# A change to a kernel

A Trainium2 kernel in raw Bass. Each change is traced through the code before it is run; then its result is given, and at the end why.

## The inputs

From the reference program:

~~~python
D_MODEL = 1024
BATCH = 1
SEQ = 1024
DEPTH = 2
EPS_RMS = 1e-6
EPS_LN = 1e-5
CONV_K = 4
CHUNK = 128
SSD_HEADS = 16
SSD_HEAD_DIM = 64
D_SSD = SSD_HEADS * SSD_HEAD_DIM
SSD_GROUPS = 2
SSD_STATE = 64
XBC = D_SSD + 2 * SSD_GROUPS * SSD_STATE
SGU_GROUPS = 8
SGU_CH = 128
D_SGU = SGU_GROUPS * SGU_CH
IN_COLS = D_SSD + XBC + SSD_HEADS + 2 * D_SGU
MIX_OUT = D_SSD + D_SGU
LRU_WIDTH = D_MODEL
LRU_HEADS = 8
LRU_BW = LRU_WIDTH // LRU_HEADS
LRU_C = 8.0
MOE_GROUPS = 4
EXPERTS_PER_GROUP = 8
N_EXPERTS = MOE_GROUPS * EXPERTS_PER_GROUP
TOP_K = 2
D_EXPERT = 512
DISPATCH_BLOCK = 128
N_EVEN = (DEPTH + 1) // 2
N_ODD = DEPTH // 2
kernel_name = "hybrid_ssd_sgu_rglru_hmoe"
~~~

The reference program's inputs, by name, type and shape:

~~~text
x: float32 [1, 1024, 1024]
norm_mix: float32 [2, 1024]
norm_ffn: float32 [2, 1024]
norm_final: float32 [1024]
ev_w_in: float32 [1, 1024, 4368]
ev_conv_w: float32 [1, 4, 1280]
ev_conv_b: float32 [1, 1280]
ev_dt_bias: float32 [1, 16]
ev_a_log: float32 [1, 16]
ev_d_skip: float32 [1, 16]
ev_ssd_norm: float32 [1, 1024]
ev_ln_v_g: float32 [1, 1024]
ev_ln_v_b: float32 [1, 1024]
ev_spatial_w: float32 [1, 8, 128, 128]
ev_spatial_b: float32 [1, 8, 128]
ev_w_out: float32 [1, 2048, 1024]
od_w_in: float32 [1, 1024, 2048]
od_conv_w: float32 [1, 4, 1024]
od_conv_b: float32 [1, 1024]
od_w_a: float32 [1, 8, 128, 128]
od_b_a: float32 [1, 1024]
od_w_i: float32 [1, 8, 128, 128]
od_b_i: float32 [1, 1024]
od_lam: float32 [1, 1024]
od_w_out: float32 [1, 1024, 1024]
moe_w_group: float32 [2, 1024, 4]
moe_b_group: float32 [2, 4]
moe_w_expert: float32 [2, 1024, 32]
moe_b_expert: float32 [2, 32]
moe_w1: float32 [2, 32, 1024, 512]
moe_w3: float32 [2, 32, 1024, 512]
moe_w2: float32 [2, 32, 512, 1024]
~~~

## The kernel

This version passes the check below. Parts that the changes do not touch are left out, as marked.

~~~python
from contextlib import ExitStack
import numpy as np
import concourse.bass as bass
from concourse import mybir
F32 = mybir.dt.float32
F32R = mybir.dt.float32r
BF16 = mybir.dt.bfloat16
I32 = mybir.dt.int32
U32 = mybir.dt.uint32
ALU = mybir.AluOpType
ACT = mybir.ActivationFunctionType
AX = mybir.AxisListType.X
P = 128
T = 1024
D = 1024
MT = T // P
KD = D // P
H = 16
HP = 64
SG = 2
NS = 64
NG = 8
CONVK = 4
XBC0, DT0, U0, V0 = 1024, 2304, 2320, 3344
XTILES = 10
NE, EG, GE = 32, 4, 8
F = 512
# ... lines 28 to 35 stand in the diff
    [("ev_w_in", 0, V0, 512), ("ev_w_in", 0, V0 + 512, 512),
     ("ev_w_in", 0, U0, 512), ("ev_w_in", 0, U0 + 512, 512),
     ("ev_w_in", 0, 0, 512), ("ev_w_in", 0, 512, 512),
     ("ev_w_in", 0, XBC0 + 1024, 272), ("ev_w_in", 0, XBC0, 512), ("ev_w_in", 0, XBC0 + 512, 512),
     ("ev_w_out", 0, 0, 512), ("ev_w_out", 0, 512, 512),
     ("ev_w_out", 1024, 0, 512), ("ev_w_out", 1024, 512, 512)]
    + [("od_w_in", 0, c, 512) for c in (0, 512, 1024, 1536)]
    + [("od_w_out", 0, 0, 512), ("od_w_out", 0, 512, 512)]
)
S_V, S_U, S_Z, S_X2, S_X0, S_A, S_B, S_I, S_O = 0, 2, 4, 6, 7, 9, 11, 13, 17
N_SL0 = 13
CV_CW, CV_CB, CV_SB = 0, 40, 50
CV_OW, CV_OB, CV_BA, CV_BI, CV_LAM, CV_N = 58, 90, 98, 106, 114, 122
NORM_MIX0, LN_G, LN_B, SSD_NORM, NORM_FFN0, NORM_MIX1, NORM_FFN1, NORM_FINAL = range(8)
# ... lines 50 to 52 left out
    def add(self, ins):
        self.n += 1
        ins.then_inc(self.sem, 1)
    def wait(self):
        self.eng.wait_ge(self.sem, self.n)
    def step(self, ins):
        self.add(ins)
        self.wait()
def trunk(nc, A, out):
    with ExitStack() as ctx:
# ... lines 63 to 69 left out
        def at(name, shape, dtype, offset):
            return nc.alloc_sbuf_tensor_at(name, shape, dtype, offset=offset)
# ... lines 72 to 77 left out
        r_v = region(32768)
        ATH = at("act_t_hi", [P, KD, T], F32R, r_at)
        ATL = at("act_t_lo", [P, KD, T], F32R, r_at + 32768)
# ... lines 81 to 83 left out
        V = at("wide", [P, MT, D], F32, r_v)
        SP1, SP2 = (V[:, i, D - P:] for i in range(2))
        MRAW = [at(f"moe_raw{i}", [P, 4, 512], F32,
                   r_raw + 8192 * i if i < 2 else r_at + 8192 * (i - 2) if i < 10 else r_v + 8192 * (i - 10))
                for i in range(12)]
        XTH = at("moe_xt_hi", [P, KD, P], F32R, r_v + 16384)
        XTL = at("moe_xt_lo", [P, KD, P], F32R, r_v + 20480)
        GTH = at("moe_gt_hi", [P, 4, P], F32R, r_v + 24576)
        GTL = at("moe_gt_lo", [P, 4, P], F32R, r_v + 26624)
        SIL = at("moe_silu", [P, F], F32, r_v + 28672)
        GAT = at("moe_gated", [P, F], F32, r_v + 30720)
        CX = [at(f"comb_x{i}", [P, D], F32, r_v + 4096 * i) for i in range(4)]
        CY = [at(f"comb_y{i}", [P, 2, D], F32, r_v + 16384 + 8192 * i) for i in range(2)]
        XD = at("ssd_xd", [P, H, HP], F32, r_whi)
        XDD = at("ssd_xdd", [P, H, HP], F32, r_whi + 4096)
        EX = [at(f"ssd_e{i}", [P, 4, P], F32, r_whi + 8192 + 2048 * i) for i in range(2)]
        STATE = at("ssd_state", [P, 8, HP], F32, r_whi + 12288)
        BM = at("ssd_b", [P, P], F32, r_whi + 14336)
        ZS = [at(f"ssd_z{i}", [P, D], F32, r_wlo + 4096 * i) for i in range(2)]
        YT = at("ssd_t", [P, H, HP], F32, r_wlo + 8192)
        YS = at("ssd_y", [P, H, HP], F32, r_wlo + 12288)
        def small(name, shape, dtype=F32):
            n = int(np.prod(shape[1:])) * (2 if dtype == BF16 else 4)
            return at(name, shape, dtype, region(n))
        CONST = small("const", [P, CONST_W])
# ... lines 109 to 116 stand in the diff
        HROW = small("head_rows", [P, 3, H])
        RB = small("router_bias", [P, 2, EG + NE])
        WR = small("router_w", [P, KD, EG + NE])
        GAM = [small(f"gain{i}", [P, D]) for i in range(2)]
        SS = small("ss", [P, 56])
        MS = small("ms", [P, 56])
        RSTD = small("rstd", [P, 56])
        GATE = small("gates", [P, MT, 2])
        VPOS = small("ovf_pos", [P, MT, 2])
        IDXA = small("block_rows", [P, 2, NE], I32)
        CUR = [small(f"cur_idx{i}", [P, 1], I32) for i in range(2)]
        CURY = [small(f"cur_row{i}", [P, 1], I32) for i in range(2)]
        REGS = small("ovf_table", [P, 16], I32)
        r_s = region(0)
        s_room = nc.sbuf_usable_end - r_s
        plans = {}
        def scratch(plan, name, shape, dtype=F32):
            n = (int(np.prod(shape[1:])) * 4 + 31) // 32 * 32
            o = plans.get(plan, 0)
            plans[plan] = o + n
            assert plans[plan] <= s_room, (plan, name, plans[plan], s_room)
            return at(f"{plan}_{name}", shape, dtype, r_s + o)
        XTILE = [scratch("norm", f"x{i}", [P, D]) for i in range(2)]
        HTILE = [scratch("norm", f"h{i}", [P, D]) for i in range(2)]
        UT = [scratch("uz", f"t{i}", [P, 512]) for i in range(2)]
        BNS = scratch("uz", "bn", [P, 2, 6])
        MV = scratch("uz", "mv", [P, MT, 2])
        WSP = scratch("uz", "spatial", [P, NG, P])
        WSPT = scratch("uz", "spatial_t", [P, NG, P])
        BCT = [scratch("ssd", n, [P, T]) for n in ("bt", "ct")]
        DT = scratch("ssd", "dt", [P, MT, H])
        ADT = scratch("ssd", "adt", [P, MT, H])
        CACC = [scratch("ssd", f"conv{i}", [P, T]) for i in range(2)]
# ... lines 150 to 155 left out
        NCL = at("ssd_ncl", [P, MT, H], F32, o_c + 2560)
        RES = [scratch("moe", f"res{i}", [P, 512]) for i in range(2)]
        HM = [scratch("moe", f"h{i}", [P, D]) for i in range(2)]
        HTF = scratch("moe", "ht", [P, KD, P])
        LOG = scratch("moe", "logits", [P, MT, EG + NE])
        G8 = scratch("route", "g8", [P, MT, 8])
        GV = scratch("route", "gv", [P, MT, 8])
        GI = scratch("route", "gi", [P, MT, 8], U32)
        EV = scratch("route", "ev", [P, MT, 8])
        EI = scratch("route", "ei", [P, MT, 8], U32)
        GIF = scratch("route", "gif", [P, MT, 1])
        EIF = scratch("route", "eif", [P, MT, 2])
        GM = scratch("route", "gmask", [P, MT, EG])
        EL = scratch("route", "el", [P, MT, NE])
# ... lines 170 to 176 stand in the diff
        DEN = scratch("route", "den", [P, MT, 4])
        assert plans["route"] <= plans["moe"] - MT * 36 * 4
        PH = at("route_ph", [P, 4, P], F32, r_v)
        NOV = at("route_nov", [P, 3, NE], F32, r_v + 2048)
        CMP = at("route_cmp", [P, NE, 7], F32, r_v + 4096)
        CMS = at("route_cms", [P, OVF, NE], F32, r_v + 8192)
        ESL = at("route_esl", [P, 16], F32, r_v + 12288)
        XG = [scratch("loop", f"xg{i}", [P, D]) for i in range(2)]
        YSB = [scratch("loop", f"y{i}", [P, D]) for i in range(2)]
        XRC = [scratch("lru", "xr", [P, T]), GAM[1]]
        RGA, RGI, RGT = (scratch("lru", n, [P, T]) for n in ("a", "i", "t"))
        LW = GAM[0][:].rearrange("p (s w j) -> p s w j", s=4, w=2)
        LSP = scratch("lru", "sp", [P, 4, 8])
        HN = [scratch("comb", f"h{i}", [P, D]) for i in range(2)]
        OHB = at("ovf_onehot", [P, 2 * MT, P], F32, r_v)
        OXG = at("ovf_xg", [P, D], F32, r_v + 8192)
        OXT = at("ovf_xt", [P, KD, P], F32, r_v + 12288)
        OSIL = at("ovf_silu", [P, F], F32, r_v + 16384)
# ... lines 195 to 200 stand in the diff
        YG = nc.dram_tensor("scratch_ysgu", [T, D], F32).ap()
# ... lines 202 to 208 stand in the diff
        dve_ch, act_ch, pool_ch = sem("dve_chain"), sem("act_chain"), sem("pool_chain")
        dve_loop = [sem("ovf_pos_set0"), sem("ovf_pos_set1")]
        raw_in = [sem(f"raw_in{i}") for i in range(12)]
        w_hi_done, w_lo_done, pass_done = sem("w_hi_done"), sem("w_lo_done"), sem("pass_done")
        step_mm, step_use = sem("step_products"), sem("step_consumed")
        n_sq, n_ms, n_rstd, n_h = sem("norm_sq"), sem("norm_ms"), sem("norm_rstd"), sem("norm_h")
        n_tr, n_hi, n_lo = sem("tile_turned"), sem("turned_hi"), sem("turned_lo")
        x_in = [sem("x_in0"), sem("x_in1")]
        tile_st = [sem("tile_stored0"), sem("tile_stored1")]
        z_st = [sem("z_stored0"), sem("z_stored1")]
        z_in = [sem("z_in0"), sem("z_in1")]
        res_in = [sem("residual_in0"), sem("residual_in1")]
        a_tok, d_tok, p_tok, g_tok = sem("act_step"), sem("dve_step"), sem("pe_step"), sem("pool_step")
        h_st, xm_st = [sem("h_stored0"), sem("h_stored1")], sem("xmid_stored")
# ... lines 223 to 227 left out
        y_st = [sem("y_stored0"), sem("y_stored1")]
        xg_in = [sem("xg_in0"), sem("xg_in1")]
        cur_set, row_set, pool_go = sem("cur_idx_set"), sem("cur_row_set"), sem("pool_go")
        o_raw, o_xg, o_yst, o_v, o_a, o_p = ([sem(f"ovf_{n}{i}") for i in range(2)]
# ... lines 232 to 255 left out
        def dve_mean(dve, q):
            dve.wait_ge(n_sq, sq_index(q))
            nc.vector.tensor_scalar(MS[:, q:q + 1], SS[:, q:q + 1], 1.0 / D, EPS_RMS, ALU.mult, ALU.add).then_inc(n_ms, 1)
# ... lines 259 to 289 left out
        def sp_slice(sp, s):
            name, r0, c0, w = SLICES[s]
            src = A[name][0, r0:r0 + D, c0:c0 + w].rearrange("(h c p) n -> h p c n", p=P, c=4)
# ... lines 293 to 345 left out
        def head_bc(t, m, n):
            return t[:, m, :].unsqueeze(2).to_broadcast([P, H, n])
        def sp_phase0(sp):
            sp.dma_start(CONST[:], A["c_f32"]).then_inc(const_in, 16)
            sp.dma_start(GAM[0][:], A["norm_mix"][0:1, :].to_broadcast([P, D])).then_inc(gain_in[0], 16)
# ... lines 351 to 362 left out
            for i, n in enumerate(("ev_dt_bias", "ev_a_log", "ev_d_skip")):
                sp.dma_start(HROW[:, i, :], A[n].to_broadcast([P, H])).then_inc(vec_in, 16)
            for l in range(2):
                sp.dma_start(RB[:, l, 0:EG], A["moe_b_group"][l:l + 1, :].to_broadcast([P, EG])).then_inc(vec_in, 16)
                sp.dma_start(RB[:, l, EG:], A["moe_b_expert"][l:l + 1, :].to_broadcast([P, NE])).then_inc(vec_in, 16)
# ... lines 368 to 407 left out
        def sp_phase1(sp):
            sp.wait_ge(n_h, MT)
            sp.dma_start(GAM[0][:], A["ev_ln_v_b"].to_broadcast([P, D])).then_inc(gain_in[0], 16)
            sp.dma_start(GAM[1][:], A["ev_ln_v_g"].to_broadcast([P, D])).then_inc(gain_in[1], 16)
# ... lines 412 to 424 left out
        def dve_phase1(dve):
            ch = dve_chain
            dve_split(dve, 1)
            for hb in range(2):
                dve.wait_ge(p_tok, 2 + hb)
                nc.vector.tensor_tensor(WSPT[:, 4 * hb:4 * hb + 4, :], PS[:, 4 + hb, :].rearrange("p (g t) -> p g t", g=4),
                                        UINC.unsqueeze(1).to_broadcast([P, 4, P]), ALU.mult).then_inc(d_tok, 1)
# ... lines 432 to 448 left out
        def dve_spatial(dve, m):
            for hb in range(2):
                dve.wait_ge(p_tok, 4 + 2 * m + hb)
                nc.vector.tensor_tensor(V[:, m, hb * 512:(hb + 1) * 512].rearrange("p (g d) -> p g d", g=4),
                                        PS[:, 4 + hb, :].rearrange("p (g d) -> p g d", g=4),
                                        COLV[:, CV_SB + 4 * hb:CV_SB + 4 * hb + 4].unsqueeze(2).to_broadcast([P, 4, P]),
                                        ALU.add).then_inc(d_tok, 1)
# ... lines 456 to 473 left out
        def pe_spatial(pe, m):
            pe.wait_ge(n_h, Q_LN + m + 1)
            for hb in range(2):
                pe.wait_ge(d_tok, 2 + 2 * (m - 1) + hb + 1 if m else 2)
# ... lines 478 to 481 left out
        def sp_phase2(sp):
            sp.wait_ge(n_h, Q_LN + MT)
            sp.dma_start(GAM[1][:], A["ev_ssd_norm"].to_broadcast([P, D])).then_inc(gain_in[1], 16)
            sp.dma_start(GAM[0][:], A["norm_ffn"][0:1, :].to_broadcast([P, D])).then_inc(gain_in[0], 16)
            for s in (3, 4):
                sp_slice(sp, s)
        def act_phase2(act):
            for n in range(2):
                act_split(act, S_U + n + 1)
                for m in range(MT):
                    u = U_U + 8 * n + m
                    act.wait_ge(step_mm, u + 1)
                    if 8 * n + m >= 2:
                        act.wait_ge(d_tok, D_U + 8 * n + m - 1)
                    nc.scalar.activation(UT[m % 2][:], PS[:, (8 * n + m) % 4, :], ACT.Gelu_apprx_tanh).then_inc(step_use, 1)
        D_U = 18
        def dve_phase2(dve):
            for n in range(2):
                dve_split(dve, S_U + n + 1)
                for m in range(MT):
# ... lines 502 to 504 left out
                    nc.vector.tensor_tensor(sl, UT[m % 2][:], sl, ALU.mult).then_inc(d_tok, 1)
        def pool_phase2(pool):
            for n in range(2):
                for m in range(MT):
                    pool.wait_ge(d_tok, D_U + 8 * n + m + 1)
# ... lines 510 to 575 left out
        def act_softplus(act):
            act.wait_ge(d_tok, D_X + 1)
# ... lines 578 to 589 left out
        def dve_phase4(dve):
            ch = dve_chain
            dve_split(dve, 7)
            for j in range(11):
# ... lines 594 to 599 left out
                if j == 4:
                    dve.wait_ge(p_tok, P_X + 1)
                    ch.step(nc.vector.tensor_tensor(DT[:], PS[:, 4, 0:MT * H].rearrange("p (m h) -> p m h", m=MT),
                                                    HROW[:, 0, :].unsqueeze(1).to_broadcast([P, MT, H]), ALU.add))
                    dt = DT[:].rearrange("p m h -> p (m h)")
                    nc.vector.scalar_tensor_tensor(out=SP1, in0=dt, scalar=-1.0, in1=dt, op0=ALU.mult, op1=ALU.max).then_inc(d_tok, 1)
                if j == 6:
# ... lines 607 to 611 left out
                    ch.step(nc.vector.tensor_tensor(ADT[:], DT[:], HROW[:, 1, :].unsqueeze(1).to_broadcast([P, MT, H]),
# ... lines 613 to 617 left out
                for tap in (2, 1, 0):
                    sh = 3 - tap
                    w = COLV[:, CV_CW + 10 * tap + t:CV_CW + 10 * tap + t + 1]
                    ins = nc.vector.scalar_tensor_tensor(out=acc[:, sh:], in0=src[:, :T - sh], scalar=w, in1=acc[:, sh:],
# ... lines 622 to 629 left out
        def dve_xs(dve, j):
            for hb in range(2):
                dve.wait_ge(p_tok, P_X + 1 + 2 * (j - 3) + hb + 1)
                nc.vector.tensor_copy(V[:, 4 * hb:4 * hb + 4, (j - 3) * P:(j - 2) * P],
                                      PS[:, 4 + hb, :].rearrange("p (m c) -> p m c", m=4)).then_inc(d_tok, 1)
        def pe_phase4(pe):
# ... lines 636 to 645 left out
            for j in range(3, 12):
# ... lines 647 to 656 left out
                if j >= 4:
                    i = j - 1
                    pe.wait_ge(a_tok, a_count(i))
                    for hb in range(2):
                        if i == 3:
                            pe.wait_ge(d_tok, D_X + 1)
                        else:
                            pe.wait_ge(d_tok, D_X + 1 + 2 * (i - 4) + hb + 1)
# ... lines 665 to 671 left out
        def sp_phase5(sp):
            sp.wait_ge(phase_s, 4 * 5)
            for m in range(MT):
                if m >= 2:
                    sp.wait_ge(d_tok, D_S1 + DPC * (m - 2) + 12)
# ... lines 677 to 679 left out
        def pe_phase5(pe):
# ... lines 681 to 683 left out
            for m in range(MT):
                d0 = D_S1 + DPC * m
                t = slice(m * P, (m + 1) * P)
                pe.wait_ge(d_tok, d0)
# ... lines 688 to 693 left out
                def decay_rows(q):
                    for i in range(4):
                        nc.tensor.matmul(PS[:, 6 + q % 2, i * P:(i + 1) * P],
                                              ADT[:, m, 4 * q + i:4 * q + i + 1].to_broadcast([P, P]), UINC,
                                              start=(i == 0), stop=False, skip_group_check=True)
                    mm = nc.tensor.matmul(PS[:, 6 + q % 2, :], IDENTB, NEGB.unsqueeze(1).to_broadcast([P, 4, P]),
                                          start=False, stop=True, skip_group_check=True)
                    mm.then_inc(p_tok, 1)
                def y_diag(q):
                    pe.wait_ge(d_tok, d0 + 5 + 2 * q)
# ... lines 704 to 729 left out
        def act_phase5(act):
            act.wait_ge(d_tok, D_S + 1)
# ... lines 732 to 734 left out
            for m in range(MT):
                d0 = D_S1 + DPC * m
                for q in range(4):
                    act.wait_ge(d_tok, d0 + 4 + 2 * q)
# ... lines 739 to 741 left out
                act.wait_ge(d_tok, d0 + 12)
                act_square(Q_SSD + m, YS[:].rearrange("p h n -> p (h n)"), V[:, m, :])
            act_turn_hi(act, T_SSD + MT - 1, MT - 1)
        def dve_phase5(dve):
# ... lines 746 to 753 left out
            nc.vector.tensor_tensor(DEC[:], ECL[:], CSC[:], ALU.subtract).then_inc(d_tok, 1)
            dve.wait_ge(a_tok, A_S1)
            ch.step(nc.vector.tensor_copy(ECL2[0:64], ECL[0:64, :, 0:8]))
            nc.vector.tensor_copy(ECL2[64:128], ECL[64:128, :, 8:16]).then_inc(d_tok, 1)
            flat = lambda t: t[:].rearrange("p h n -> p (h n)")
            for m in range(MT):
                d0, p0, a0 = D_S1 + DPC * m, P_S1 + PPC * m, A_S1 + APC * m
                dve.wait_ge(d_tok, d0)
                xs = V[:, m, :].rearrange("p (h n) -> p h n", h=H)
                nc.vector.tensor_tensor(XD[:], xs, head_bc(DT, m, HP), ALU.mult).then_inc(d_tok, 1)
                dve.wait_ge(d_tok, d0 + 1)
                nc.vector.tensor_tensor(XDD[:], XD[:], head_bc(DEC, m, HP), ALU.mult).then_inc(d_tok, 1)
                dve.wait_ge(p_tok, p0 + 1)
                nc.vector.tensor_copy(BM[:], PS[:, 4, 256:256 + P]).then_inc(d_tok, 1)
# ... lines 768 to 770 left out
                for q in range(4):
                    e = EX[q % 2]
                    dve.wait_ge(p_tok, p0 + r_at[q])
                    nc.vector.tensor_tensor(e[:], PS[:, 6 + q % 2, :].rearrange("p (i t) -> p i t", i=4),
                                            CSC[:, m, 4 * q:4 * q + 4].unsqueeze(2).to_broadcast([P, 4, P]),
                                            ALU.subtract).then_inc(d_tok, 1)
                    dve.wait_ge(a_tok, a0 + q + 1)
                    nc.vector.tensor_tensor(e[:], e[:], PS[:, 4 + q // 2, 0:P].unsqueeze(1).to_broadcast([P, 4, P]),
                                            ALU.mult).then_inc(d_tok, 1)
# ... lines 780 to 786 left out
                ch.step(nc.vector.tensor_tensor(YT[:], xs, HROW[:, 2, :].unsqueeze(2).to_broadcast([P, H, HP]), ALU.mult))
                ch.step(nc.vector.tensor_tensor(YS[:], YS[:], YT[:], ALU.add))
                dve.wait_ge(z_in[m % 2], zs_count(m))
                nc.vector.tensor_tensor(flat(YS), flat(YS), ZS[m % 2][:], ALU.mult).then_inc(d_tok, 1)
                ch.step(nc.vector.tensor_tensor(STATE[:], STATE[:], ECL2[:, m, :].unsqueeze(2).to_broadcast([P, 8, HP]),
                                                ALU.mult))
                dve.wait_ge(p_tok, p0 + 11)
                nc.vector.tensor_tensor(STATE[:], STATE[:], PS[:, 4, :].rearrange("p (h n) -> p h n", n=HP),
                                        ALU.add).then_inc(d_tok, 1)
# ... lines 796 to 925 left out
            def add(n, m):
                u = U_A + 16 + 8 * n + m
                dve.wait_ge(step_mm, u + 1)
                sl = V[:, m, n * 512:(n + 1) * 512]
                nc.vector.tensor_tensor(sl, PS[:, (u - U_A) % 4, :], sl, ALU.add).then_inc(step_use, 1)
# ... lines 931 to 937 left out
        OV_R, OP_R = 0, 0
# ... lines 939 to 941 left out
        def act_route(act, layer):
            act.wait_ge(d_tok, D_R[layer] + 1)
            nc.scalar.activation(TMP[:], TMP[:], ACT.Exp)
            nc.scalar.activation(BK[:, :, 0:1], BK[:, :, 0:1], ACT.Exp).then_inc(a_tok, 1)
        def pe_route(pe, layer):
            pe.wait_ge(d_tok, D_R[layer] + 2)
            for i in range(MT - 1):
                nc.tensor.matmul(PS[:, 0, (i + 1) * NE:MT * NE].rearrange("p (m e) -> p m e", e=NE), ONES,
                                 MM[:, i, :].unsqueeze(1).to_broadcast([P, MT - 1 - i, NE]), start=(i == 0), stop=False,
                                 skip_group_check=True)
            nc.tensor.matmul(PS[:, 0, 0:MT * NE], USTR, MM[:].rearrange("p m e -> p (m e)"), start=False, stop=True,
                             skip_group_check=True)
            for i in range(MT):
                mm = nc.tensor.matmul(PS[:, 1, 0:NE], ONES, MM[:, i, :], start=(i == 0), stop=(i == MT - 1))
            mm.then_inc(p_tok, 1)
# ... lines 957 to 963 stand in the diff
        def dve_route(dve, layer):
            ch = dve_chain
            d = D_R[layer]
            bc3 = lambda a, n: a.to_broadcast([P, MT, n])
            ch.add(nc.vector.memset(G8[:, :, EG:], -BIG))
            ch.add(nc.vector.tensor_copy(G8[:, :, 0:EG], LOG[:, :, 0:EG]))
            ch.wait()
            for m in range(MT):
                ch.add(nc.vector.max(GV[:, m, :], G8[:, m, :]))
            ch.wait()
            for m in range(MT):
                ch.add(nc.vector.max_index(GI[:, m, :], GV[:, m, :], G8[:, m, :]))
            ch.wait()
            ch.step(nc.vector.tensor_copy(GIF[:], GI[:, :, 0:1]))
            ch.add(nc.vector.tensor_tensor(TMP[:], LOG[:, :, 0:EG], bc3(GV[:, :, 0:1], EG), ALU.subtract))
            ch.step(nc.vector.tensor_tensor(GM[:], IOTA[:, 0:EG].unsqueeze(1).to_broadcast([P, MT, EG]), bc3(GIF[:], EG),
                                            ALU.is_equal))
            ch.step(nc.vector.tensor_scalar(GM[:], GM[:], BIG, -BIG, ALU.mult, ALU.add))
            ch.step(nc.vector.tensor_tensor(EL[:].rearrange("p m (g e) -> p m g e", g=EG),
                                            LOG[:, :, EG:].rearrange("p m (g e) -> p m g e", g=EG),
                                            GM[:].unsqueeze(3).to_broadcast([P, MT, EG, GE]), ALU.add))
            for m in range(MT):
                ch.add(nc.vector.max(EV[:, m, :], EL[:, m, :]))
            ch.wait()
            for m in range(MT):
                ch.add(nc.vector.max_index(EI[:, m, :], EV[:, m, :], EL[:, m, :]))
            ch.add(nc.vector.tensor_tensor(BK[:, :, 0:1], EV[:, :, 1:2], EV[:, :, 0:1], ALU.subtract))
            ch.wait()
            nc.vector.tensor_copy(EIF[:], EI[:, :, 0:2]).then_inc(d_tok, 1)
            dve.wait_ge(d_tok, d + 1)
            for k in range(2):
                ch.add(nc.vector.tensor_tensor(OH[:, k], IOTA[:, 0:NE].unsqueeze(1).to_broadcast([P, MT, NE]),
                                               bc3(EIF[:, :, k:k + 1], NE), ALU.is_equal))
# ... lines 997 to 1003 stand in the diff
            ch.step(nc.vector.tensor_reduce(DEN[:, :, 0:1], TMP[:], AX, ALU.add))
            ch.step(nc.vector.tensor_scalar(DEN[:, :, 1:2], BK[:, :, 0:1], 1.0, None, ALU.add))
            ch.step(nc.vector.tensor_tensor(DEN[:, :, 2:3], DEN[:, :, 0:1], DEN[:, :, 1:2], ALU.mult))
            ch.step(nc.vector.reciprocal(GATE[:, :, 0:1], DEN[:, :, 2:3]))
            ch.step(nc.vector.tensor_tensor(GATE[:, :, 1:2], GATE[:, :, 0:1], BK[:, :, 0:1], ALU.mult))
            dve.wait_ge(p_tok, P_R[layer] + 1)
            pos = PS[:, 0, 0:MT * NE].rearrange("p (m e) -> p m e", e=NE)
            for k in range(2):
                ch.step(nc.vector.tensor_tensor(PR[:], pos, OH[:, k], ALU.mult))
                ch.step(nc.vector.tensor_reduce(POSK[:, :, k:k + 1], PR[:], AX, ALU.add))
            for i in range(2 * MT):
                m, k = divmod(i, 2)
                if i >= 4:
                    dve.wait_ge(o_p[layer], OP_R + i - 3)
                nc.vector.tensor_scalar(PH[:, i % 4, :], IOTA, POSK[:, m, k:k + 1], None, ALU.is_equal).then_inc(o_v[layer], 1)
            ch.step(nc.vector.tensor_copy(NOV[:, 0, :], PS[:, 1, 0:NE]))
            ch.step(nc.vector.tensor_tensor(CMP[:], NOV[:, 0, :].unsqueeze(2).to_broadcast([P, NE, 7]),
                                            THRESH.unsqueeze(1).to_broadcast([P, NE, 7]), ALU.is_gt))
            ch.step(nc.vector.tensor_reduce(NOV[:, 1, :], CMP[:], AX, ALU.add))
            ch.step(nc.vector.tensor_tensor_scan(NOV[:, 2, :], ONES[:, 0:NE], NOV[:, 1, :], 0.0, ALU.mult, ALU.add))
            ch.step(nc.vector.tensor_tensor(CMS[:], NOV[:, 2, :].unsqueeze(1).to_broadcast([P, OVF, NE]),
                                            SLOTI.unsqueeze(2).to_broadcast([P, OVF, NE]), ALU.is_le))
            ch.step(nc.vector.tensor_reduce(ESL[:, 0:OVF], CMS[:], AX, ALU.add))
            ch.step(nc.vector.tensor_scalar(ESL[:, 0:OVF], ESL[:, 0:OVF], float(NE - 1), None, ALU.min))
            ch.step(nc.vector.tensor_copy(ESL[:, OVF:OVF + 1], NOV[:, 2, NE - 1:NE]))
            nc.vector.tensor_copy(REGS[:], ESL[:]).then_inc(d_tok, 1)
            ch.step(nc.vector.tensor_tensor(NOV[:, 0, :], NOV[:, 2, :], NOV[:, 1, :], ALU.subtract))
            ch.step(nc.vector.tensor_scalar(NOV[:, 0, :], NOV[:, 0, :], float(BLK), float((NE - 1) * BLK), ALU.mult, ALU.add))
            for k in range(2):
                ch.step(nc.vector.tensor_tensor(PR[:], OH[:, k], NOV[:, 0, :].unsqueeze(1).to_broadcast([P, MT, NE]), ALU.mult))
                ch.step(nc.vector.tensor_reduce(BK[:, :, k:k + 1], PR[:], AX, ALU.add))
            ch.step(nc.vector.tensor_scalar(EIF[:], EIF[:], float(BLK), None, ALU.mult))
            ch.step(nc.vector.tensor_tensor(BK[:], BK[:], EIF[:], ALU.subtract))
            ch.step(nc.vector.tensor_scalar(VPOS[:], POSK[:], float(BLK), None, ALU.is_ge))
            ch.step(nc.vector.tensor_tensor(BK[:], BK[:], VPOS[:], ALU.mult))
            ch.step(nc.vector.tensor_tensor(BK[:], BK[:], EIF[:], ALU.add))
# ... lines 1040 to 1047 stand in the diff
                return j, j, 0
            if isinstance(i, int) and i == HALF:
                n = UNITS - 2 + j
                return n, n % 12, n // 12
            if par:
                return i * 12 + (4 + j), (4 + j) % 12, i + (4 + j) // 12
            return i * 12 + (j - 2), (10 + j) % 12, i + ((10 + j) // 12 - 1)
        def part(i, par, j):
            return unit(i if isinstance(i, int) else 1, par, j)[0] % 4
        def raw_base(layer, slot):
            return 16 * (N_SL0 + (len(SLICES) - N_SL0 + 16) * layer) if slot < 2 else 16 * 16 * layer
        def sp_moe_loads(sp, layer, i, par, j0, j1):
            e = i * 2 + par
            for j in range(j0, j1):
                n, slot, _ = unit(i, par, j)
                if not isinstance(n, int) or n >= 12:
                    sp.wait_ge(m_lo, n + (UNITS * layer - 11))
                if j < 4 and not (isinstance(i, int) and i == HALF):
                    w = A["moe_w1" if j < 2 else "moe_w3"][layer][bass.ds(e, 1)]
                    src = w.rearrange("o (h c p) n -> (o h) p c n", p=P, c=4)[j % 2]
                else:
                    w = A["moe_w2"][layer][bass.ds(e - 1, 1)]
# ... lines 1070 to 1078 left out
        def sp_moe(sp, layer):
            if layer == 0:
                sp.wait_ge(n_h, Q_SSD + MT)
                sp.dma_start(GAM[1][:], A["norm_mix"][1:2, :].to_broadcast([P, D])).then_inc(gain_in[1], 16)
            else:
                sp.dma_start(GAM[1][:], A["norm_final"].rearrange("(o n) -> o n", o=1).to_broadcast([P, D]))\
# ... lines 1085 to 1087 left out
            with sp.Fori(2, HALF) as i:
                for par in range(2):
                    sp_moe_loads(sp, layer, i, par, 0, 6)
            sp_moe_loads(sp, layer, HALF, 0, 0, 2)
        def pe_moe(pe, layer):
# ... lines 1093 to 1100 left out
            def turn_x(i, par):
                pe.wait_ge(xg_in[par], i * 16 + 16 * (HALF * layer + 1))
                pe.wait_ge(m_xlo, i * 4 + (2 * par + c2))
                for hb in range(2):
                    for c in range(4):
                        k = 4 * hb + c
                        t = nc.tensor.transpose(PS[:, 5 + hb, c * P:(c + 1) * P], XG[par][:, k * P:(k + 1) * P], IDENT)
# ... lines 1108 to 1131 left out
            with pe.Fori(1, HALF - 1) as i:
# ... lines 1133 to 1140 left out
            i = HALF - 1
# ... lines 1142 to 1148 left out
            down(HALF, 0, 0)
        def act_moe(act, layer):
            c1, c2, cu = NE * layer, 2 * NE * layer, UNITS * layer
            def hi(i, par, j):
                n, slot, lap = unit(i, par, j)
                act.wait_ge(raw_in[slot], lap * 16 + (raw_base(layer, slot) + 16))
                if not isinstance(n, int) or n >= 4:
# ... lines 1156 to 1165 left out
            def y_out(i, par, j0):
                si, sp_ = (i, 0) if par else (i - 1, 1)
                if not isinstance(i, int) or i + HALF * layer > 1:
                    act.wait_ge(y_st[par], i * 16 + 16 * (HALF * layer - 1))
                for h in range(2):
                    act.wait_ge(m_unit, unit(si, sp_, j0 + h)[0] + (cu + 1))
                    nc.scalar.activation(YSB[par][:, h * 512:(h + 1) * 512], PS[:, 3 + h, :], ACT.Copy).then_inc(m_yev, 1)
# ... lines 1173 to 1176 left out
            def step(i, par):
                e = 2 * i + par if isinstance(i, int) else NE
                hi(i, par, 0)
                hi(i, par, 1)
                x_hi(i, par)
                hi(i, par, 2)
                hi(i, par, 3)
                if e >= 1:
                    g_hi(i, par)
                if e >= 2:
                    y_out(i, par, 4)
                if e >= 1:
                    hi(i, par, 4)
                    hi(i, par, 5)
                silu(i, par)
# ... lines 1192 to 1195 left out
            with act.Fori(2, HALF) as i:
                step(i, 0)
                step(i, 1)
            g_hi(HALF, 0)
            y_out(HALF, 0, 4)
            hi(HALF, 0, 0)
            hi(HALF, 0, 1)
            y_out(HALF, 1, 0)
        def dve_moe(dve, layer):
# ... lines 1205 to 1226 left out
            def step(i, par):
                e = 2 * i + par if isinstance(i, int) else NE
                lo(i, par, 0)
                lo(i, par, 1)
                if e >= 1:
                    gate(i, par)
                x_lo(i, par)
                lo(i, par, 2)
                lo(i, par, 3)
                if e >= 1:
                    g_lo(i, par)
                    lo(i, par, 4)
                    lo(i, par, 5)
            step(0, 0)
            step(0, 1)
            with dve.Fori(1, HALF) as i:
                step(i, 0)
                step(i, 1)
            gate(HALF, 0)
            g_lo(HALF, 0)
            lo(HALF, 0, 0)
            lo(HALF, 0, 1)
        def pool_moe(pool, layer):
            c2 = 2 * NE * layer
            def gather(i, par):
                e = i * 2 + par
                if not isinstance(i, int) or e >= 2:
                    pool.wait_ge(m_xtr, i * 4 + (2 * par - 2 + c2))
                pool.wait_ge(d_tok, D_R[layer] + 4)
                nc.gpsimd.tensor_copy(CUR[par][:], IDXA[:, 1, bass.ds(e, 1)]).then_inc(cur_set, 1)
# ... lines 1257 to 1281 stand in the diff
            for f in range(NE - 4, NE):
                scatter(f // 2, f % 2)
            for i in range(2):
                pool.wait_ge(y_st[i], 16 * HALF * (layer + 1))
        OV_B, OP_B = OV_R + 2 * MT, OP_R + 2 * MT - 1
        O_UNITS = [MRAW[2 + i] for i in range(6)]
        def ovf_loop(eng, body, each=None):
            n = eng.value_load(REGS[0:1, OVF:OVF + 1], min_val=0, max_val=OVF)
            with eng.If(n > 0):
                body(0)
                if each:
                    each(0)
                with eng.If(n > 1):
                    with eng.Fori(1, OVF) as s:
                        with eng.If(n > s):
                            body(s)
                        if each:
                            each(s)
        def sp_ovf(sp, layer):
            sp.wait_ge(m_lo, UNITS * (layer + 1))
            def body(s):
                sp.wait_ge(o_p[layer], s * 5 + OP_B)
                e = sp.value_load(REGS[0:1, bass.ds(s, 1)], min_val=0, max_val=NE - 1)
                for i, name in enumerate(("moe_w1", "moe_w3")):
                    w = A[name][layer][bass.ds(e, 1)].rearrange("o (h c p) n -> (o h) p c n", p=P, c=4)
                    for h in range(2):
                        sp.dma_start(O_UNITS[2 * i + h][:], w[h]).then_inc(o_raw[layer], 16)
                w = A["moe_w2"][layer][bass.ds(e, 1)].rearrange("o (c p) (h n) -> (o h) p c n", p=P, n=512)
                for h in range(2):
                    sp.dma_start(O_UNITS[4 + h][:], w[h]).then_inc(o_raw[layer], 16)
# ... lines 1312 to 1355 stand in the diff
                mm.then_inc(o_p[layer], 1)
            ovf_loop(pe, body)
        def act_ovf(act, layer):
            def body(s):
                act.wait_ge(o_p[layer], s * 5 + (OP_B + 3))
                nc.scalar.activation(OSIL[:], PS[:, 0, :], ACT.Silu).then_inc(o_a[layer], 1)
            ovf_loop(act, body)
        def dve_ovf(dve, layer):
            def body(s):
                op = s * 5 + OP_B
                dve.wait_ge(dve_loop[layer], s + 1)
                nc.vector.tensor_tensor(OHB[:], IOTA.unsqueeze(1).to_broadcast([P, 2 * MT, P]),
# ... lines 1368 to 1375 stand in the diff
                nc.vector.tensor_tensor(OGAT[:], OSIL[:], PS[:, 1, :], ALU.mult).then_inc(o_v[layer], 1)
                dve.wait_ge(o_p[layer], op + 4)
                nc.vector.tensor_copy(OGT[:].rearrange("p c t -> p (c t)"), PS[:, 2, :]).then_inc(o_v[layer], 1)
                dve.wait_ge(o_p[layer], op + 5)
                nc.vector.tensor_copy(OY[:], two_banks(3)).then_inc(o_v[layer], 1)
            def each(s):
                dve.wait_ge(dve_loop[layer], s + 1)
                nc.vector.tensor_scalar(VPOS[:], VPOS[:], -float(BLK), None, ALU.add).then_inc(dve_loop[layer], 1)
# ... lines 1384 to 1390 stand in the diff
                        sp.wait_ge(n_h, Q_NEXT[layer] + m - 3)
                        if layer == 0:
                            sp.wait_ge(x2_st[m % 4], 16)
                    sp.dma_start(CX[m % 4][:], rows(XM, m)).then_inc(cx_in[m % 4], 16)
                    if m >= 2:
                        sp.wait_ge(c_add, 2 * MT * layer + 2 * m - 2)
                    sp.dma_start(CY[m % 2][:], y2[m * P:(m + 1) * P]).then_inc(cy_in[m % 2], 16)
                if m >= 2:
                    i = m - 2
                    if layer == 0:
                        sp.wait_ge(c_add, 2 * i + 2)
                        sp.dma_start(rows(X2, i), CX[i % 4][:]).then_inc(x2_st[i % 4], 16)
                    else:
                        sp.wait_ge(n_h, Q_FIN + i + 1)
# ... lines 1405 to 1530 left out
        def dve_phase11(dve):
# ... lines 1532 to 1541 left out
            for j in range(2 * KD + 1):
                if j in (4, 8, 12):
                    dve_split(dve, S_I + 1 + j // 4)
                if KD <= j < 2 * KD:
# ... lines 1546 to 1548 left out
                    for tap in (2, 1, 0):
                        sh = 3 - tap
                        w = COLV[:, CV_OW + 8 * tap + t:CV_OW + 8 * tap + t + 1]
                        ins = nc.vector.scalar_tensor_tensor(out=acc[:, sh:], in0=src[:, :T - sh], scalar=w, in1=acc[:, sh:],
# ... lines 1553 to 1568 left out
        def sp_phase12(sp):
            sp.wait_ge(phase_s, 4 * 12)
            sp.dma_start(GAM[0][:], A["norm_ffn"][1:2, :].to_broadcast([P, D])).then_inc(gain_in[0], 16)
# ... lines 1572 to 1730 left out
                pe_moe(pe, layer)
                finished(pe, 9 + 6 * layer)
                pe_ovf(pe, layer)
                finished(pe, 10 + 6 * layer)
                pe_combine(pe, layer)
                if layer == 0:
                    finished(pe, 11)
def constants():
    c = np.zeros((P, CONST_W), np.float32)
    r = np.arange(P)
    c[:, 0:P] = np.eye(P)
    c[:, P:2 * P] = r[:, None] <= r[None, :]
    c[:, 2 * P:3 * P] = r[:, None] < r[None, :]
    c[:, 3 * P:4 * P] = r[None, :]
# ... lines 1745 to 1753 stand in the diff
    return c
def kernel(**inputs):
    import concourse.bacc as bacc
    from concourse.bass_utils import run_bass_kernel_spmd
    nc = bacc.Bacc("TRN2", target_bir_lowering=False, num_devices=1)
    arrays, aps = {}, {}
    for name, a in list(inputs.items()) + [("c_f32", constants())]:
        a = np.ascontiguousarray(a)
        arrays[f"in_{name}_dram"] = a
        aps[name] = nc.dram_tensor(f"in_{name}_dram", a.shape, mybir.dt.from_np(a.dtype), kind="ExternalInput").ap()
    out = nc.dram_tensor("out_0_dram", (1, T, D), F32, kind="ExternalOutput").ap()
    trunk(nc, aps, out[0])
    r = run_bass_kernel_spmd(nc, [arrays], core_ids=[0])
    return r.results[0]["out_0_dram"]
~~~

## The check

Each version is built for the chip and then run in the instruction-level simulator with its race detector on. The run must end, and the outputs must be finite and agree with the reference within bounds. A version can fail by a data race, a semaphore race, a deadlock, NaN or inf, wrong values, a read of memory that it has not written, or a refusal by the build. The simulator fills memory that was never written with NaN and refuses most reads of bytes that still belong to an earlier tile. The race detector takes semaphore waits and drains, with what follows from them, as order. Queue order serves between TensorE's matmuls and transposes, except in the row-tile case below; on another engine it does not order a compute instruction's write after an earlier compute instruction's read, whatever the distance. It also counts as data races, when nothing orders them, two engines on one PSUM bank and 32-partition quadrant, reads included; two matmuls from different row tiles of one tiling mode into one bank and quadrant; and two Pool instructions in which different Q7 cores both read or both write the same 16 partitions, the cores being counted from each operand's start partition. A wait on an engine's compute instruction covers its earlier compute instructions. Most reads of SBUF or PSUM bytes last written under another tensor's name are refused, padding included.

## Change 1, to the kernel above

~~~diff
--- before.py
+++ after.py
@@ -28,8 +28,7 @@
 LRU_C = 8.0
 BLK = 128
 OVF = (2 * T) // BLK - 1
-NOROW, T2 = 4096, 2048
-CONST_W = 5 * P + 80
+CONST_W = 5 * P + 96
 EPS_RMS, EPS_LN = 1e-6, 1e-5
 BIG = 1e30
 SLICES = (
@@ -109,8 +108,8 @@
         IDENT, UINC, USTR, IOTA, ONES = (CONST[:, P * i:P * (i + 1)] for i in range(5))
         MISC = CONST[:, 5 * P:]
         THRESH, SLOTI, MHALF = MISC[:, 8:15], MISC[:, 16:31], MISC[:, 32:33]
-        WHO = MISC[:, 40:40 + 4 * MT].rearrange("p (m k w) -> p m k w", k=2, w=2)
-        EMPTY = MISC[:, 34:36]
+        WHO = MISC[:, 40:40 + 6 * MT].rearrange("p (m k w) -> p m k w", k=2, w=3)
+        PART, SPARE = MISC[:, 33:34], MISC[:, 34:35]
         CBF = small("const_bf", [P, 2 * P], BF16)
         IDENTB, NEGB = CBF[:, 0:P], CBF[:, P:2 * P]
         COLV = small("colvecs", [P, CV_N])
@@ -170,7 +169,7 @@
         OH = scratch("route", "onehot", [P, 2, MT, NE])
         MM = scratch("route", "mask", [P, MT, NE])
         PR = scratch("route", "prod", [P, MT, NE])
-        OT = scratch("route", "oht", [P, 2, MT, 2, NE])
+        OT = scratch("route", "oht", [P, 2, MT, 3, NE])
         POSK = scratch("route", "posk", [P, MT, 2])
         BK = scratch("route", "bk", [P, MT, 2])
         TMP = scratch("route", "tmp", [P, MT, 4])
@@ -195,6 +194,7 @@
         OGAT = at("ovf_gated", [P, F], F32, r_v + 18432)
         OGT = at("ovf_gt", [P, 4, P], F32, r_v + 20480)
         OY = at("ovf_y", [P, D], F32, r_v + 22528)
+        OROW = at("ovf_row", [P, 1], F32, r_v + 26720)
         OIDX = [at(f"ovf_idx{i}", [P, 1], I32, r_v + 26624 + 32 * i) for i in range(2)]
         PS = ctx.enter_context(nc.psum_tensor("psum", [P, 8, 512], F32))
         ZD = nc.dram_tensor("scratch_z", [T, D], F32).ap()
@@ -202,7 +202,7 @@
         XM = nc.dram_tensor("scratch_xmid", [T, D], F32).ap()
         X2 = nc.dram_tensor("scratch_x2", [T, D], F32).ap()
         HD = nc.dram_tensor("scratch_h", [T, D], F32).ap()
-        YB = nc.dram_tensor("scratch_y", [2 * T, D], F32).ap()
+        YB = nc.dram_tensor("scratch_y", [2 * T + P, D], F32).ap()
         phase_s = sem("phase_finished")
         const_in, vec_in, wsp_in, wr_in = sem("const_in"), sem("vectors_in"), sem("spatial_w_in"), sem("router_w_in")
         gain_in = [sem("gain_in0"), sem("gain_in1")]
@@ -957,7 +957,7 @@
             for i in range(2 * MT):
                 m, k = divmod(i, 2)
                 pe.wait_ge(o_v[layer], OV_R + i + 1)
-                mm = nc.tensor.matmul(PS[:, 2, 0:2 * NE], PH[:, i % 4, :], OT[:, k, m].rearrange("p w e -> p (w e)"), start=(i == 0), stop=(i == 2 * MT - 1))
+                mm = nc.tensor.matmul(PS[:, 2, 0:3 * NE], PH[:, i % 4, :], OT[:, k, m].rearrange("p w e -> p (w e)"), start=(i == 0), stop=(i == 2 * MT - 1))
                 if i < 2 * MT - 1:
                     mm.then_inc(o_p[layer], 1)
             mm.then_inc(p_tok, 1)
@@ -997,7 +997,7 @@
             ch.wait()
             nc.vector.tensor_tensor(MM[:], OH[:, 0], OH[:, 1], ALU.add).then_inc(d_tok, 1)
             for k in range(2):
-                for w in range(2):
+                for w in range(3):
                     ch.add(nc.vector.tensor_tensor(OT[:, k, :, w], OH[:, k], WHO[:, :, k, w:w + 1].to_broadcast([P, MT, NE]),
                                                    ALU.mult))
             dve.wait_ge(a_tok, A_R[layer] + 1)
@@ -1040,8 +1040,9 @@
             ch.step(nc.vector.tensor_tensor(BK[:], BK[:], POSK[:], ALU.add))
             nc.vector.tensor_scalar(VPOS[:], BK[:], -float(NE * BLK), None, ALU.add).then_inc(dve_loop[layer], 1)
             dve.wait_ge(p_tok, P_R[layer] + 2)
-            nc.vector.tensor_tensor(IDXA[:], PS[:, 2, 0:2 * NE].rearrange("p (w e) -> p w e", w=2),
-                                    EMPTY.unsqueeze(2).to_broadcast([P, 2, NE]), ALU.add).then_inc(d_tok, 1)
+            ch.step(nc.vector.tensor_scalar(NOV[:, 0, :], PS[:, 2, NE:2 * NE], PART, SPARE, ALU.mult, ALU.add))
+            ch.add(nc.vector.tensor_tensor(IDXA[:, 0, :], NOV[:, 0, :], PS[:, 2, 0:NE], ALU.add))
+            nc.vector.tensor_copy(IDXA[:, 1, :], PS[:, 2, 2 * NE:3 * NE]).then_inc(d_tok, 1)
         UNITS, HALF = 6 * NE, NE // 2
         def unit(i, par, j):
             if isinstance(i, int) and 2 * i + par == 0:
@@ -1257,25 +1258,24 @@
                 pool.wait_ge(cur_set, e + (NE * layer + 1))
                 pool.sem_inc(pool_go, 1)
                 pool.indirect_dma_start(out=XG[par][:], out_offset=None, in_=HD[:, :],
-                                        in_offset=bass.IndirectOffsetOnAxis(ap=CUR[par][:, 0:1], axis=0),
-                                        bounds_check=T - 1, oob_is_err=False).then_inc(xg_in[par], 16)
+                                        in_offset=bass.IndirectOffsetOnAxis(ap=CUR[par][:, 0:1], axis=0)).then_inc(xg_in[par], 16)
             def scatter(i, par):
                 f = i * 2 + par
                 pool.wait_ge(m_yev, i * 4 + (2 * par + 2 + c2))
                 pool.wait_ge(d_tok, D_R[layer] + 4)
                 nc.gpsimd.tensor_copy(CURY[par][:], IDXA[:, 0, bass.ds(f, 1)]).then_inc(row_set, 1)
                 pool.wait_ge(row_set, f + (NE * layer + 1))
+                if not isinstance(f, int) or f + layer:
+                    pool.wait_ge(y_st[1 - par], i * 16 + 16 * (HALF * layer + par))
                 pool.sem_inc(pool_go, 1)
                 pool.indirect_dma_start(out=YB[:, :], out_offset=bass.IndirectOffsetOnAxis(ap=CURY[par][:, 0:1], axis=0),
-                                        in_=YSB[par][:], in_offset=None,
-                                        bounds_check=2 * T - 1, oob_is_err=False).then_inc(y_st[par], 16)
-            for par in range(2):
-                nc.gpsimd.memset(XG[par][:], 0.0).then_inc(pool_ch, 1)
-            pool.wait_ge(pool_ch, 3 * layer + 2)
-            for i in range(2):
+                                        in_=YSB[par][:], in_offset=None).then_inc(y_st[par], 16)
+            for i in range(3):
                 for par in range(2):
                     gather(i, par)
-            with pool.Fori(2, HALF) as i:
+                    if i == 2:
+                        scatter(i - 2, par)
+            with pool.Fori(3, HALF) as i:
                 for par in range(2):
                     gather(i, par)
                     scatter(i - 2, par)
@@ -1312,44 +1312,40 @@
             ovf_loop(sp, body)
         def pool_ovf(pool, layer):
             def body(s):
-                pool.wait_ge(o_v[layer], s * 6 + (OV_B + 2))
+                pool.wait_ge(o_v[layer], s * 7 + (OV_B + 3))
                 pool.sem_inc(pool_go, 1)
                 pool.indirect_dma_start(out=OXG[:], out_offset=None, in_=HD[:, :],
-                                        in_offset=bass.IndirectOffsetOnAxis(ap=OIDX[1][:, 0:1], axis=0),
-                                        bounds_check=T - 1, oob_is_err=False).then_inc(o_xg[layer], 16)
-                pool.wait_ge(o_v[layer], s * 6 + (OV_B + 6))
+                                        in_offset=bass.IndirectOffsetOnAxis(ap=OIDX[1][:, 0:1], axis=0)).then_inc(o_xg[layer], 16)
+                pool.wait_ge(o_v[layer], s * 7 + (OV_B + 7))
                 pool.sem_inc(pool_go, 1)
                 pool.indirect_dma_start(out=YB[:, :], out_offset=bass.IndirectOffsetOnAxis(ap=OIDX[0][:, 0:1], axis=0),
-                                        in_=OY[:], in_offset=None,
-                                        bounds_check=2 * T - 1, oob_is_err=False).then_inc(o_yst[layer], 16)
+                                        in_=OY[:], in_offset=None).then_inc(o_yst[layer], 16)
                 pool.wait_ge(o_yst[layer], s * 16 + 16)
-            nc.gpsimd.memset(OXG[:], 0.0).then_inc(pool_ch, 1)
-            pool.wait_ge(pool_ch, 3 * layer + 3)
             ovf_loop(pool, body)
         def pe_ovf(pe, layer):
             def body(s):
-                ov = s * 6 + OV_B
+                ov = s * 7 + OV_B
                 pe.wait_ge(o_v[layer], ov + 1)
                 for i in range(2 * MT):
-                    mm = nc.tensor.matmul(PS[:, 2, 0:2], OHB[:, i, :], WHO[:, i // 2, i % 2, :], start=(i == 0),
+                    mm = nc.tensor.matmul(PS[:, 2, 0:3], OHB[:, i, :], WHO[:, i // 2, i % 2, :], start=(i == 0),
                                           stop=(i == 2 * MT - 1))
                 mm.then_inc(o_p[layer], 1)
                 pe.wait_ge(o_xg[layer], s * 16 + 16)
                 for k in range(KD):
                     mm = nc.tensor.transpose(PS[:, 5 + k // 4, k % 4 * P:(k % 4 + 1) * P], OXG[:, k * P:(k + 1) * P], IDENT)
                 mm.then_inc(o_p[layer], 1)
-                pe.wait_ge(o_v[layer], ov + 3)
+                pe.wait_ge(o_v[layer], ov + 4)
                 pe.wait_ge(o_raw[layer], s * 96 + 96)
                 for i in range(2):
                     for k in range(KD):
                         mm = nc.tensor.matmul(PS[:, i, :], OXT[:, k, :], O_UNITS[2 * i + k // 4][:, k % 4, :], start=(k == 0),
                                               stop=(k == KD - 1))
                 mm.then_inc(o_p[layer], 1)
-                pe.wait_ge(o_v[layer], ov + 4)
+                pe.wait_ge(o_v[layer], ov + 5)
                 for c in range(4):
                     mm = nc.tensor.transpose(PS[:, 2, c * P:(c + 1) * P], OGAT[:, c * P:(c + 1) * P], IDENT)
                 mm.then_inc(o_p[layer], 1)
-                pe.wait_ge(o_v[layer], ov + 5)
+                pe.wait_ge(o_v[layer], ov + 6)
                 for h in range(2):
                     for c in range(4):
                         mm = nc.tensor.matmul(PS[:, 3 + h, :], OGT[:, c, :], O_UNITS[4 + h][:, c, :], start=(c == 0), stop=(c == 3))
@@ -1368,8 +1364,10 @@
                                         VPOS[:].rearrange("p m k -> p (m k)").unsqueeze(2).to_broadcast([P, 2 * MT, P]),
                                         ALU.is_equal).then_inc(o_v[layer], 1)
                 dve.wait_ge(o_p[layer], op + 1)
-                nc.vector.tensor_tensor(OIDX[0][:], PS[:, 2, 0:1], EMPTY[:, 0:1], ALU.add)
-                nc.vector.tensor_tensor(OIDX[1][:], PS[:, 2, 1:2], EMPTY[:, 1:2], ALU.add).then_inc(o_v[layer], 1)
+                nc.vector.tensor_scalar(OROW[:], PS[:, 2, 1:2], PART, SPARE, ALU.mult, ALU.add).then_inc(o_v[layer], 1)
+                dve.wait_ge(o_v[layer], s * 7 + (OV_B + 2))
+                nc.vector.tensor_tensor(OIDX[0][:], OROW[:], PS[:, 2, 0:1], ALU.add)
+                nc.vector.tensor_copy(OIDX[1][:], PS[:, 2, 2:3]).then_inc(o_v[layer], 1)
                 dve.wait_ge(o_p[layer], op + 2)
                 nc.vector.tensor_copy(OXT[:].rearrange("p k t -> p (k t)"), two_banks(5)).then_inc(o_v[layer], 1)
                 dve.wait_ge(o_a[layer], s + 1)
@@ -1384,7 +1382,7 @@
             ovf_loop(dve, body, each)
         Q_NEXT = (Q_MIX1, Q_FIN)
         def sp_combine(sp, layer):
-            y2 = YB.rearrange("(t k) d -> t k d", k=2)
+            y2 = YB[0:2 * T, :].rearrange("(t k) d -> t k d", k=2)
             for m in range(MT + 2):
                 if m < MT:
                     if m >= 4:
@@ -1745,9 +1743,9 @@
     c[:, 4 * P:5 * P] = 1.0
     misc = c[:, 5 * P:]
     token = P * np.arange(MT)[None, :, None] + r[:, None, None]
-    who = np.stack([2 * token + np.arange(2) - NOROW, token + 0 * np.arange(2) - T2], -1)
-    misc[:, 40:40 + 4 * MT] = who.reshape(P, -1)
-    misc[:, 34], misc[:, 35] = NOROW, T2
+    k = np.arange(2)
+    misc[:, 40:40 + 6 * MT] = np.stack([2 * token + k - 2 * T, 0 * (token + k) - 1, token + 0 * k], -1).reshape(P, -1)
+    misc[:, 33], misc[:, 34] = r, 2 * T + r
     misc[:, 8:15] = BLK * (np.arange(7) + 1)
     misc[:, 16:16 + OVF] = np.arange(OVF)
     misc[:, 32] = -0.5
~~~

### Trace

1. The diff, in order.
- Constants: `NOROW`, `T2` go; `CONST_W` becomes 5P+96. `WHO` is 48 columns, w=3. `EMPTY` gives way to `PART` (col 33) and `SPARE` (col 34).
- `OT` gains a third w plane. `OROW` is new at r_v+26720. `YB` gets P more rows.
- `pe_route`: 96 columns in bank 2. `dve_route`: three w planes, and `IDXA` is made in three instructions through `NOV[:, 0, :]`.
- `pool_moe`: bounds checks and `XG` memsets go, scatter waits on `y_st[1 - par]`, i=2 is peeled.
- Overflow: 7 `o_v` increments per body, the `OXG` memset goes, `OROW` step added. Combine slices `YB[0:2 * T]`.
- `constants()` fills the new columns.

2. Do the constants fit and line up? `MISC` is 96 wide and `WHO` takes 40:88. `SLOTI` ends at 31, `MHALF` is 32, so 33 and 34 are free. `token` is (128,8,1) and `k` is (2,), so the stack is (128,8,2,3) and reshapes to 48 in (m k w) order, as `WHO` reads it. `CONST` grows by 64 bytes per partition; the whole region total depends on omitted lines.

3. Route scratch. `OT` is 2·8·3·32·4 = 6144 bytes.
- G8, GV, GI, EV, EI 1280, GIF 32, EIF 64, GM 128, EL 1024 give 2528.
- OH 2048, MM 1024, PR 1024 give 6624; OT gives 12768; POSK 64, BK 64, TMP 128, DEN 128 give 13152.
- The moe plan is 4096+8192+4096+1152 = 17536, less 1152 is 16384. The assert holds by 3232 bytes.
- `YSB[1]` starts at 12288 and now overlaps the tail of route scratch (OT's end, POSK, BK, TMP, DEN). Its first writer is ACT after an expert's products, which need a gather behind `d_tok, D_R[layer] + 4`. That increment follows DVE's last use of BK and the wait on `P_R[layer] + 2`, which follows PE's last read of OT.

4. Are the index values right? A filled position sums exactly one row: w0 = 2·token+k−2048, w1 = −1, w2 = token. `NOV` = −r+2048+r = 2048, and adding w0 gives 2·token+k. An empty position has zeros: row 2048+r, gather index 0. Maximum row is 2175 and `YB` has 2176 rows. All are small integers, exact in fp32. Every gather index is 0..1023.

5. Operand legality. `OT[:, k, m]` is [P,3,32], contiguous, 96 columns in one bank. The `tensor_scalar` reads PSUM with [P,1] SBUF scalars of one dtype. The add takes `NOV` from SBUF and one PSUM tensor, inside the one-PSUM-input limit that the Trainium skill's PSUM page gives. Output goes to int32 SBUF.

6. Ordering in `dve_route`. The earlier read of `NOV[:, 0, :]` was in a `ch.step` product with OH, so the overwrite is ordered. The new write is a `ch.step` before the add reads it. The add carries only `ch.add`, but the next copy increments `d_tok`, and a wait on it covers the add.

7. Can a weight load hit `NOV` late? `MRAW[10]` covers r_v..r_v+8191, with `NOV` at 2048. The gate before the first SP loads is in omitted lines. The printed code shows that Pool's old `XG` memset wrote over PR with no local wait, so Pool at least enters this phase behind DVE's route work. Nothing printed shows SP entering earlier than `d_tok` +4, so no fault can be drawn here.

8. Removed memsets. `XG` rows were cleared because skipped rows stayed unwritten. Every one of the 128 indices is now valid, so each gather writes the whole tile before PE reads it under `xg_in`. The same goes for `OXG`. The removed `pool_ch` waits ordered only the memsets. Token 0's row in an empty slot is finite and goes only to a spare row.

9. Spare rows are shared by all scatters: is that a DRAM write race? Within one scatter, 2048+r is unique by partition. Between scatters, layer 0:
- f=0: no wait, nothing before it.
- f=1 (i=0, par=1): `y_st[0]` ≥ 0+16·1 = 16, after f=0.
- f=2 (i=1, par=0): `y_st[1]` ≥ 16, after f=1.
- f=27 (i=13, par=1): `y_st[0]` ≥ 208+16 = 224, the 14th on that semaphore.
- f=31: `y_st[0]` ≥ 240+16 = 256, after f=30.
- Layer 1, f=0: `y_st[1]` ≥ 256, after f=31 of layer 0.
Only one DMA is in flight per semaphore, so no mixed increments can meet the value.

10. Loop peel. Gathers run i = 0, 1, 2, then 3..15. Scatters run 0 at i=2, 1..13 in the loop, then f = 28..31. All 32 appear once. Could the wait deadlock? The previous scatter is already issued on this queue and its completion needs no later instruction.

11. Overflow counts. The sequence is OHB 1, OROW 2, OIDX 3, OXT 4, OGAT 5, OGT 6, OY 7. Pool waits on +3 and +7; PE on +1, +4, +5, +6; DVE on +2. `OV_B` = 16 stays. No printed wait keeps the factor 6.

12. `OROW` bytes. `OY` ends at 26624, `OIDX` sits at 26624 and 26656, `OROW` at 26720: disjoint. It is written before its read, with a wait between. Its rewrite in the next body comes after DVE's wait on `o_a`, behind PE's wait on +4, which follows the read. Its old owner `GTL` was last read by PE before the `o_p` +1 that DVE awaits.

13. `OIDX[0]` in body s+1 against scatter s reading its offsets: DVE waits on `o_p` +1, which PE gives without waiting on `o_yst`. No printed line orders this pair when two overflow slots run. The edit keeps this relation: the write stays behind the same `o_p` wait. It remains a residual doubt and not a new failure.

14. Overflow scatters also use spare rows. `pool_moe` ends by waiting on both `y_st` at 256·(layer+1), and each body waits on `o_yst`, so these serialise, into layer 1 as well. Combine reads only rows 0..2047, all of them real rows.

15. Weighing. Indices, counts, space and first writers all close. The riskiest new access is the repeated write of rows 2048..2175 by successive scatters; `pool.wait_ge(y_st[1 - par], i * 16 + 16 * (HALF * layer + par))` closes it. The remaining doubt lies in omitted gates and step 13. The forecast is that the version passes.

Verdict before the run: it passes the check (chance of passing: 87 in 100).

### Result

The version passed the check.

## Why change 1 passed

A near version failed with a data race:

~~~text
RaceCondition: Single-core race (core 0)
WRITE(scratch_y) without proper synchronization with prior op WRITE(scratch_y) that updates y_stored0 to 16, but this WRITE only waited on y_stored0 >= 0. Both are SDMA packets (numbered per (queue, engine) ring, over the whole run, in the order their producers registered them): prior is packet #53 on SWDGE queue 0 (qPoolDynamic) engine 8; current is packet #55 on SWDGE queue 0 (qPoolDynamic) engine 8: same ring (engine 8), but no packet from #53 up to (not including) #55 carries DMB or WB, and a bit on the later packet itself orders nothing before it. Remedy: DMB or WB on the earlier packet ( [cut]
[cut]
~~~

From that version to this one:

~~~diff
--- before.py
+++ after.py
@@ -1266,11 +1266,15 @@
                 nc.gpsimd.tensor_copy(CURY[par][:], IDXA[:, 0, bass.ds(f, 1)]).then_inc(row_set, 1)
                 pool.wait_ge(row_set, f + (NE * layer + 1))
+                if not isinstance(f, int) or f + layer:
+                    pool.wait_ge(y_st[1 - par], i * 16 + 16 * (HALF * layer + par))
                 pool.sem_inc(pool_go, 1)
                 pool.indirect_dma_start(out=YB[:, :], out_offset=bass.IndirectOffsetOnAxis(ap=CURY[par][:, 0:1], axis=0),
                                         in_=YSB[par][:], in_offset=None).then_inc(y_st[par], 16)
-            for i in range(2):
+            for i in range(3):
                 for par in range(2):
                     gather(i, par)
-            with pool.Fori(2, HALF) as i:
+                    if i == 2:
+                        scatter(i - 2, par)
+            with pool.Fori(3, HALF) as i:
                 for par in range(2):
                     gather(i, par)
~~~

The easiest place to break is the new spare block of `YB`. An empty position now gets row 2048+r instead of an out-of-range row that the bounds check dropped. Two successive scatters with partition r empty in both therefore write the same DRAM row.

The line that keeps this right is `pool.wait_ge(y_st[1 - par], i * 16 + 16 * (HALF * layer + par))`. It asks for 16 before f=1, 16 on the other semaphore before f=2, 224 before f=27, and 256 before f=0 of layer 1. Each value is the full count of the scatter just before.

The near version lacks this wait and its guard. Its message reports two unordered writes of `scratch_y`: the prior one takes `y_stored0` to 16, and the later one had waited only for `y_stored0` >= 0. That is likely f=0 against f=1. Both packets sit on the same SWDGE ring, engine 8.

The rule comes from the message and from the Trainium skill's DMA page: a shared queue does not order the writes of two DMAs, and the full completion count does. No line of combine reads the spare rows, since `y2` takes `YB[0:2 * T, :]`. The unordered spare writes would thus reach no output by the printed code; that is not run on a chip.

The trace in hindsight. The forecast was right. Step 9 decided it: it asked whether scatters share the spare rows and closed that with the wait which the near version lacks. Steps 10 and 14 carry the order through the peeled trips, the overflow scatters and layer 1. Step 7, and the region total in step 2, rest on left-out lines.

The result settles space, legality, the `IDXA` index values within the check's bounds, and the removed `XG` memsets. Step 13 stays open: no printed line orders the `OIDX[0]` write of body s+1 after scatter s. A simulator pass settles nothing about the chip there.

To carry over. When a change replaces dropped out-of-range scatter rows with real spare rows, check that successive scatters which can hit the same spare row each wait for the previous one's full completion count, across buffers, loop edges and layers.
